# A change to a kernel

A Trainium2 kernel in Tile for eight cores. Each change is traced through the code before it is run; then its result is given, and at the end why.

## The inputs

From the reference program:

~~~python
D_MODEL = 2048
BATCH = 1
SEQ = 512
DEPTH = 1
GRID_W = 64
ROPE_THETA = 10000.0
Q_BLOCK = 128
RMS_EPS = 1e-6
MLA_HEADS = 8
MLA_Q_RANK = 512
MLA_KV_RANK = 256
MLA_NOPE_DIM = 128
MLA_ROPE_DIM = 64
MLA_V_DIM = 128
GQA_HEADS = 8
GQA_KV_HEADS = 2
GQA_HEAD_DIM = 128
GQA_GROUP = GQA_HEADS // GQA_KV_HEADS
N_EXPERTS = 16
EC_CAPACITY = 2
EXPERT_FF = 1024
IN_WIDTHS = (
    MLA_Q_RANK,
    MLA_KV_RANK,
    MLA_ROPE_DIM,
    GQA_HEADS * GQA_HEAD_DIM,
    GQA_KV_HEADS * GQA_HEAD_DIM,
    GQA_KV_HEADS * GQA_HEAD_DIM,
    D_MODEL,
    D_MODEL,
)
IN_COLS = sum(IN_WIDTHS)
IN_SPLITS = tuple(int(s) for s in np.cumsum(IN_WIDTHS)[:-1])
kernel_name = "hybrid_mla_gqa_axial_ec_moe_encoder"
_drawn_inputs = setup_float32
def setup_float32(seed: int = 0) -> dict:
    key = jax.random.key(0)
    ks = jax.random.split(key, 24)
    f32 = jnp.float32
    L = DEPTH
    def w(k, shape, fan_in):
        return jax.random.normal(k, shape, f32) * (fan_in ** -0.5)
    def gain(k, shape):
        return 1.0 + 0.02 * jax.random.normal(k, shape, f32)
    return {
        "x": jax.random.normal(ks[0], (BATCH, SEQ, D_MODEL), f32),
        "c": jax.random.normal(ks[1], (BATCH, D_MODEL), f32),
        "w_ada": w(ks[2], (L, D_MODEL, 6 * D_MODEL), D_MODEL),
        "b_ada": 0.02 * jax.random.normal(ks[3], (L, 6 * D_MODEL), f32),
        "g_mix": gain(ks[4], (L, D_MODEL)),
        "w_in": w(ks[5], (L, D_MODEL, IN_COLS), D_MODEL),
        "g_cq": gain(ks[6], (L, MLA_Q_RANK)),
        "g_ckv": gain(ks[7], (L, MLA_KV_RANK)),
        "w_uq": w(ks[8], (L, MLA_Q_RANK, MLA_HEADS * (MLA_NOPE_DIM + MLA_ROPE_DIM)), MLA_Q_RANK),
        "w_ukv": w(ks[9], (L, MLA_KV_RANK, MLA_HEADS * (MLA_NOPE_DIM + MLA_V_DIM)), MLA_KV_RANK),
        "g_qn": gain(ks[10], (L, GQA_HEAD_DIM)),
        "g_kn": gain(ks[11], (L, GQA_HEAD_DIM)),
        "w_br_a": w(ks[12], (L, MLA_HEADS * MLA_V_DIM, D_MODEL), MLA_HEADS * MLA_V_DIM),
        "w_br_b": w(ks[13], (L, GQA_HEADS * GQA_HEAD_DIM, D_MODEL), GQA_HEADS * GQA_HEAD_DIM),
        "w_out": w(ks[14], (L, D_MODEL, D_MODEL), D_MODEL),
        "g_ffn": gain(ks[15], (L, D_MODEL)),
        "w_router": w(ks[16], (L, D_MODEL, N_EXPERTS), D_MODEL),
        "w_e_gate": w(ks[17], (L, N_EXPERTS, D_MODEL, EXPERT_FF), D_MODEL),
        "w_e_up": w(ks[18], (L, N_EXPERTS, D_MODEL, EXPERT_FF), D_MODEL),
        "w_e_down": w(ks[19], (L, N_EXPERTS, EXPERT_FF, D_MODEL), EXPERT_FF),
        "g_final": gain(ks[20], (D_MODEL,)),
    }
def setup_float32(seed=0):
    import zlib
    import numpy as np
    out = dict(_drawn_inputs(seed))
    spreads = {}
    factors = {'g_mix': 6.085,
     'g_cq': 8.0,
     'g_ckv': 8.0,
     'g_qn': 8.0,
     'g_kn': 7.905,
     'g_ffn': 2.917,
     'g_final': 2.875}
    for name, (base, spread) in spreads.items():
        noise = np.random.default_rng([zlib.crc32(name.encode()), seed]).standard_normal(out[name].shape)
        drawn = base * np.exp(spread * noise) if base else spread * noise
        out[name] = __import__('jax').numpy.asarray(drawn.astype(out[name].dtype))
    for name, factor in factors.items():
        out[name] = (out[name] * factor).astype(out[name].dtype)
    return out
def setup_inputs():
    return {k: jnp.asarray(v).astype(jnp.bfloat16) for k, v in setup_float32(0).items()}
~~~

## The kernel

This version passes the check below. Parts that the changes do not touch are left out, as marked.

~~~python
import numpy as np
import concourse.bass as bass
from concourse import mybir
BF = mybir.dt.bfloat16
F16 = mybir.dt.float16
F32 = mybir.dt.float32
AF = mybir.ActivationFunctionType
OP = mybir.AluOpType
AX = mybir.AxisListType
EIGHT = ("core_a", "core_b", "hbm")
GROUPS = [list(range(8))]
EPS = 1e-6
def input_shard_spec():
    return {
        "g_cq": (None, EIGHT),
        "g_ckv": (None, EIGHT),
        "w_e_gate": (None, EIGHT, None, None),
        "w_e_up": (None, EIGHT, None, None),
        "w_e_down": (None, EIGHT, None, None),
    }
def _tables():
    t = np.arange(512)
    f = (10000.0 ** (-np.arange(32, dtype=np.float32) / 32)).astype(np.float32)
    def ang(pos):
        return pos.astype(np.float32)[:, None] * f[None, :]
    a1, ar, ac = ang(t), ang(t // 64), ang(t % 64)
    tab = np.stack(
        [np.cos(ar), np.cos(ac), np.sin(ar), np.sin(ac), np.cos(a1), np.sin(a1)], 1
    )
    return np.ascontiguousarray(
        tab.reshape(4, 128, 192).transpose(1, 0, 2).astype(np.float32)
    )
def _consts():
    i = np.arange(128)
    pair = np.zeros((128, 128), np.float32)
    pair[i, i] = 1
    pair[i, (i + 64) % 128] = 1
    tri = (i[None, :] < i[:, None]).astype(np.float32)
    iota = np.tile(np.arange(64, dtype=np.float32)[None], (128, 1))
    ind = np.zeros((128, 2), np.float32)
    ind[0:64, 0] = 1
    ind[64:96, 1] = 1
    return np.concatenate([pair, tri, iota, ind], 1)
def kernel(tc, ins, outs):
    nc = tc.nc
    out = outs[0][0]
    pid = nc.sync.partition_id()
    vpid = nc.vector.partition_id()
    tabs_d = nc.inline_tensor(_tables(), name="rope_tabs")
    idn_d = nc.inline_tensor(np.eye(128, dtype=np.float32), name="idn_tab")
    cst_d = nc.inline_tensor(_consts(), name="cst_tab")
    from contextlib import ExitStack
    es = ExitStack()
    with es:
# ... lines 55 to 57 left out
        def ps(dtype=F32, tag="ps"):
            return pp.tile(
                [128, 512 if dtype == F32 else 1024], dtype, tag=tag, bufs=6 if tag == "ps" else 2, name=tag
            )
        uid = [0]
        def wt(shape, dtype, tag=None, bufs=1):
            uid[0] += 1
            nm = f"{tag or 't'}_{uid[0]}"
            return cpool.tile(shape, dtype, tag=tag or nm, bufs=bufs, name=nm)
        def at(kb, shape, dtype):
            uid[0] += 1
            nm = f"ar{kb}_{uid[0]}".replace(".", "p")
            return arena.tile(shape, dtype, tag=nm, bufs=1, name=nm, offset=int(kb * 1024))
        def act(o, i, func=AF.Copy, **kw):
            return nc.scalar.activation(o, i, func, **kw)
        def vts(o, i, s1, op0, s2=None, op1=None, eng=None, **kw):
            e = eng or nc.vector
            if op1 is None:
                return e.tensor_scalar(o, i, s1, None, op0, **kw)
            return e.tensor_scalar(o, i, s1, s2, op0, op1, **kw)
        def vtt(o, a, b, op, eng=None):
            return (eng or nc.vector).tensor_tensor(o, a, b, op)
        def vstt(o, a, s, b, op0, op1, **kw):
            return nc.vector.scalar_tensor_tensor(o, a, s, b, op0, op1, **kw)
        mm = nc.tensor.matmul
        tr = nc.tensor.transpose
        chain = []
        SYNC = mybir.DependencyInfo(
            mybir.DependencyClass.Sync, mybir.DependencyReason.DATA
        )
        def wload(o, i, k=3, free=False):
            d = nc.sync.dma_start(out=o, in_=i)
            if free:
                return d
            if k and len(chain) >= k:
                tc.add_manual_dep(d.ins, chain[-k].ins.name, SYNC, reason="throttle")
            chain.append(d)
            return d
        def group(dsts):
            return tc.collective(replica_groups=GROUPS, shared_outs=[d[:] for d in dsts], sems=len(dsts))
        def send(cc, j, pairs, **kw):
            inc = 0
            for d, s in pairs:
                inc += cc.remote_dma_broadcast_einops(d, s, remote_sem=cc.sems[j], **kw)
            cc.wait_inc(cc.sems[j], inc, acquire=[d for d, _ in pairs])
        AG = dict(repeat="R p f -> S p R f")
        def rstd_pow(o, ss, scale):
            vts(o, ss, scale, OP.mult, EPS, OP.add)
            nc.gpsimd.tensor_tensor(o, o, mhalf[:, 0 : o.shape[1]], OP.pow)
        idn = wt([128, 128], F32)
        mhalf = wt([128, 16], F32)
        nc.gpsimd.memset(mhalf[:], -0.5)
        xbf = at(0, [128, 4, 2048], BF)
        xr = ins["x"][0].rearrange("(t p) c -> t p c", p=128)
        rows = wt([128, 128], BF)
        for a, b, nm in ((0, 16, "c"), (16, 112, "b_ada"), (112, 128, "g_mix")):
            wload(rows[a:b], ins[nm][0].rearrange("(t p) -> t p", p=128), free=True)
        nc.scalar.dma_start(out=idn[:], in_=idn_d[:, :])
        for t in range(4):
            wload(xbf[:, t], xr[t], k=0)
        wada1 = at(16, [128, 16, 2, 256], BF)
        wadar = ins["w_ada"][0].rearrange("(t p) c -> p t c", p=128)
        for kk in range(2):
            for j in range(2):
                wload(
                    wada1[:, kk * 8 : kk * 8 + 8, j],
                    wadar[:, kk * 8 : kk * 8 + 8, bass.ds(pid * 256 + j * 2048, 256)],
                    k=0,
                )
        wz = at(160, [128, 16, 264], BF)
        wv = at(168.25, [128, 16, 128], BF)
        winr = ins["w_in"][0].rearrange("(t p) c -> p t c", p=128)
        kvh = pid // 4
        for kk in range(2):
            s = slice(kk * 8, kk * 8 + 8)
            wload(wz[:, s, 96:224], winr[:, s, bass.ds(pid * 128 + 832, 128)], k=2)
            wload(wz[:, s, 0:64], winr[:, s, bass.ds(pid * 64, 64)], k=2)
            wload(wz[:, s, 64:96], winr[:, s, bass.ds(pid * 32 + 512, 32)], k=2)
            wload(wz[:, s, 224:232], winr[:, s, bass.ds(pid * 8 + 768, 8)], k=2)
            wload(wz[:, s, 232:264], winr[:, s, bass.ds(pid * 32 + 1856, 32)], k=2)
        tabs = at(176, [128, 4, 6, 32], F32)
        wload(tabs[:].rearrange("p t a f -> p t (a f)"), tabs_d[:, :, :], k=2)
        gqk = wt([128, 2, 128], BF)
        wload(gqk[:, 0], ins["g_qn"].broadcast_to([128, 128]), free=True)
        wload(gqk[:, 1], ins["g_kn"].broadcast_to([128, 128]), free=True)
        gA = wt([96, 1], BF)
        wload(gA[0:64], ins["g_cq"].rearrange("a b -> b a"), free=True)
        wload(gA[64:96], ins["g_ckv"].rearrange("a b -> b a"), free=True)
        cst = wt([128, 322], F32)
        wload(cst[:], cst_d[:, :], free=True)
        pairt, tri, iota, ind = cst[:, 0:128], cst[:, 128:256], cst[:, 256:320], cst[0:96, 320:322]
        wload(wv[:], winr[:, :, bass.ds(kvh * 128 + 2112, 128)], k=2)
        wuq = at(172.5, [128, 4, 192], BF)
        wukv = at(174, [128, 2, 256], BF)
        for s in range(4):
            wload(
                wuq[:, s],
                ins["w_uq"][0].rearrange("(R s p) c -> s R p c", R=8, s=4)[s][
                    :, :, bass.ds(pid * 192, 192)
                ],
                k=2,
            )
        for s in range(2):
            wload(
                wukv[:, s],
                ins["w_ukv"][0].rearrange("(R s p) c -> s R p c", R=8, s=2)[s][
                    :, :, bass.ds(pid * 256, 256)
                ],
                k=2,
            )
        wada2 = at(32, [128, 4, 16, 256], BF)
        for j in range(4):
            for kk in range(2):
                s = slice(kk * 8, kk * 8 + 8)
                wload(wada2[:, j, s], wadar[:, s, bass.ds(pid * 256 + (2 + j) * 2048, 256)])
        wg = at(64, [128, 16, 512], BF)
        for j in range(2):
            for kk in range(2):
                s = slice(kk * 8, kk * 8 + 8)
                wload(
                    wg[:, s, j * 256 : (j + 1) * 256],
                    winr[:, s, bass.ds(pid * 256 + 2368 + j * 2048, 256)],
                )
        wrt = wt([128, 16, 16], BF)
# ... lines 182 to 211 left out
        wzero = wt([128, 512], BF)
        nc.gpsimd.memset(wzero[:], 0.0)
        pw = ps(tag="pg")
        for _ in range(16):
# ... lines 216 to 224 left out
        scf = wt([128, 16], F32)
        vstt(scf[:], th[:], 1.0, cols[:, 0:16], OP.add, OP.mult)
        vts(scf[:], scf[:], 0.5, OP.mult)
        sc2 = wt([128, 16, 2], F16)
        nc.vector.tensor_copy(sc2[:, :, 0], scf[:])
        vtt(sc2[:, :, 1], scf[:], sc2[:, :, 0], OP.subtract)
        b3 = cols[:].rearrange("p (s t) -> p s t", t=16)
        idh = wt([128, 128], F16)
        nc.vector.tensor_copy(idh[:], idn[:])
        rstdx = wt([128, 4], F32)
        jk = at(112, [128, 2048], BF)
        xnT = at(128, [128, 16, 512], F32)
        for t in range(4):
            r = rstdx[:, t : t + 1]
            act(jk[:], xbf[:, t], AF.Square, accum_out=r)
            rstd_pow(r, r, 1.0 / 2048)
            dgh = wt([128, 128], BF, tag="dgh", bufs=2)
            dgl = wt([128, 128], BF, tag="dgl", bufs=2)
            vts(dgh[:], idn[:], r, OP.mult)
            vstt(dgl[:], idn[:], r, dgh[:], OP.mult, OP.subtract)
            for g in range(4):
                p = ps()
                for j in range(4):
                    k = g * 4 + j
                    for i, d in enumerate((dgh, dgl)):
                        mm(
                            p[:, j * 128 : (j + 1) * 128],
                            lhsT=xbf[:, t, k * 128 : (k + 1) * 128],
                            rhs=d[:],
                            start=i == 0,
# ... lines 255 to 263 left out
        def modcols(w, o, tag="ps"):
            p = ps(tag=tag)
            for ct in range(2):
                for k in range(16):
                    mm(
                        p[:, ct * 2 : ct * 2 + 2],
                        lhsT=w(k, ct),
                        rhs=sc2[:, k],
                        start=k == 0,
                        stop=k == 15,
                    )
            nc.vector.tensor_reduce(o, p[:, 0:4].rearrange("p (c h) -> p c h", h=2), AX.X, OP.add)
        mall = wt([128, 8, 4], F32)
        with group([mall]) as cc:
            for j in range(2):
                modcols(lambda k, ct: wada1[:, k, j, ct * 128 : (ct + 1) * 128], mown[:, j * 2 : j * 2 + 2])
            send(cc, 0, [(mall[:], mown[:])], **AG)
        shc = wt([128, 16], F32)
        ac = wt([128, 16], F32)
        mv = mall[:].rearrange("p r (j c) -> p j r c", j=2)
        vtt(shc[:].rearrange("p (r c) -> p r c", c=2), mv[:, 0], b3[:, 1].rearrange("p (r c) -> p r c", c=2), OP.add)
        vtt(ac[:].rearrange("p (r c) -> p r c", c=2), mv[:, 1], b3[:, 2].rearrange("p (r c) -> p r c", c=2), OP.add)
        vstt(ac[:], ac[:], 1.0, b3[:, 7], OP.add, OP.mult)
        gneg = at(175, [128, 2, 128], F32)
        vts(gneg[:], gqk[:], -1.0, OP.mult, eng=nc.gpsimd)
        T1 = [at(182 + 2 * j, [128, 4, 128], F32) for j in range(2)]
        T2 = [at(186 + 2 * j, [128, 4, 128], F32) for j in range(2)]
        for j in range(2):
            for h in range(2):
                v = lambda a: a.rearrange("p t (a h f) -> p t a h f", a=2, h=2)[:, :, :, h]
                g = lambda a, hh: a[:, j].rearrange("p (a h f) -> p a h f", a=2, h=2)[:, :, hh].unsqueeze(1).broadcast_to([128, 4, 2, 32])
                vtt(v(T1[j][:]), tabs[:, :, 0:2], g(gqk, h), OP.mult, eng=nc.gpsimd)
# ... lines 296 to 301 left out
        lat = es_lat.enter_context(group([cqT, ckvT, ssall, kall]))
# ... lines 303 to 333 left out
        for t in range(4):
            (act if t % 2 else nc.vector.tensor_copy)(qk[0][:, t], zp[t][:, 0:128])
        pss = ps()
        for t in range(4):
            mm(pss[:, t * 2 : t * 2 + 2], lhsT=sq[:, t * 128 : (t + 1) * 128], rhs=ind, start=True, stop=True)
        ssm = wt([128, 8], F32)
        nc.vector.tensor_copy(ssm[:], pss[:, 0:8])
        am = amine[:].rearrange("p a b -> p (a b)")
        send(lat, 0, [(cqT[:], am[0:64])], repeat="R (s p) f -> S (R p) s f", sizes=dict(s=4, p=16))
        send(lat, 1, [(ckvT[:], am[64:96])], repeat="R (s p) f -> S (R p) s f", sizes=dict(s=2, p=16))
        send(lat, 2, [(ssall[:], ssm[:])], **AG)
        send(lat, 3, [(kall[:], kko[:].rearrange("p a b -> p (a b)"))], **AG)
        es_lat.close()
        GU = []
        def gu_load(e, hf):
            for nm in ("w_e_gate", "w_e_up"):
                r = ins[nm][0, e].rearrange("(t p) c -> p t c", p=128)
                w = at(16 * len(GU), [128, 16, 512], BF)
                for i in range(4):
                    wload(w[:, i * 4 : i * 4 + 4], r[:, i * 4 : i * 4 + 4, hf * 512 : (hf + 1) * 512])
                GU.append(w)
        DN = []
        DSLOT = [160, 168, 128, 136, 0, 8, 16, 24]
        def dn_load(c):
            for e in range(2):
                r = ins["w_e_down"][0, e].rearrange("(t p) (h j c) -> p t h j c", p=128, h=2, j=4)
                w = at(DSLOT[len(DN)], [128, 8, 2, 256], BF)
                for h in range(2):
                    wload(w[:, :, h], r[:, :, h, c])
                DN.append(w)
        vh = at(153, [128, 4, 128], F16)
        va = at(154, [128, 4, 128], F16)
        sg = at(149, [128, 4, 512], F16)
        def gate(m):
            p = ps(tag="pg")
            for k in range(16):
                mm(p[:], lhsT=wg[:, k, m * 128 : (m + 1) * 128], rhs=hhi[:, k], start=k == 0, stop=k == 15)
                if k % 4 == 3 and k < 15:
                    yield
            act(sg[:, m], p[:], AF.Tanh, scale=0.5)
            yield
        def vproj():
            p = ps(tag="pg")
# ... lines 377 to 389 left out
        def modrest():
            for j in range(4):
                modcols(lambda k, ct: wada2[:, j, k, ct * 128 : (ct + 1) * 128], mc[:, j], tag="pg")
                yield
        def chain_of(*gens):
            for g in gens:
                yield from g
        filler = chain_of(vproj(), modrest(), gate(0), gate(1), gate(2), gate(3))
        def fill(n):
            for _ in range(n):
                if next(filler, 0) is None:
                    continue
        fill(4)
        def halves(z, h):
            return z.rearrange("p (x h f) -> p x h f", h=2, f=32)[:, :, h]
        def rope_big(j, rows_scale=None):
            rt2 = at(190, [128, 512], F32)
            tmq = at(192, [128, 512], F32)
            z = qk[j][:].rearrange("p t f -> p (t f)")
            t2 = T2[j][:].rearrange("p t f -> p (t f)")
            for h in range(2):
                vtt(halves(rt2[:], h), halves(z, 1 - h), halves(t2, h), OP.mult, eng=nc.gpsimd)
            vtt(tmq[:], z, T1[j][:].rearrange("p t f -> p (t f)"), OP.mult)
            vtt(z, tmq[:], rt2[:], OP.add)
        def sumsq(j, o):
            jq = at(192, [128, 4, 128], F32)
            act(jq[:].rearrange("p t f -> p (t f)"), qk[j][:].rearrange("p t f -> p (t f)"), AF.Square)
            nc.vector.tensor_reduce(o, jq[:], AX.X, OP.add)
        SPL = dict(qh=112, kh=114, qnh=116, knh=118, qrh=120, krh=122)
        def split(src, n, name):
            d = at(SPL[name], [n, 2, 512], F16)
            act(d[:, 0], src[0:n, :])
            vtt(d[:, 1], src[0:n, :], d[:, 0], OP.subtract)
            return d
# ... lines 424 to 540 left out
        att = es_att.enter_context(group([oaall, oball]))
        def scores(hd, t):
            pairs, scale = heads[hd][0:2]
            S = ps()
# ... lines 545 to 563 left out
        def ptrans(hd, t, pe, dg):
            pt = ps()
            for k in range(4):
                mm(pt[:, k * 128 : (k + 1) * 128], lhsT=pe[:, k * 128 : (k + 1) * 128], rhs=dg[:], start=True, stop=True)
            dst = PTs[hd][:, :, t * 128 : (t + 1) * 128]
            s = pt[:].rearrange("p (k q) -> p k q", k=4)
            if t % 2:
                act(dst, s)
            else:
                nc.vector.tensor_copy(dst, s)
        def finish_head(hd):
            _, _, v, oT, oall = heads[hd]
            o = ps()
            for k in range(4):
                mm(o[:], lhsT=v[:, k], rhs=PTs[hd][:, k], start=k == 0, stop=k == 3)
            act(oT[:], o[:])
            send(att, hd, [(oall[:], oT[:])], **AG)
        units = [(hd, t) for hd in range(2) for t in range(4)]
        prev = None
        for u in units:
            cur = (u, scores(*u))
# ... lines 585 to 587 left out
                if prev[0] == (0, 3):
                    finish_head(0)
            prev = cur
        fill(2)
        ptrans(*prev[0], *prev[1])
        finish_head(1)
        es_att.close()
        fill(100)
        gu_load(1, 0)
        for j, s in enumerate((3, 4, 5, 6)):
            vtt(mc[:, j], mc[:, j], b3[:, s, bass.ds(vpid * 2, 2)], OP.add)
        m24 = wt([128, 2, 2], F32)
        nc.vector.tensor_copy(m24[:, 0], mc[:, 1])
        nc.vector.tensor_copy(m24[:, 1], mc[:, 3])
        m24a = wt([128, 8, 4], F32)
        es_m = ExitStack()
        mall2 = [at(112 + 8 * m, [128, 8, 512], F16) for m in range(2)]
        mrg = es_m.enter_context(group([m24a, *mall2]))
        send(mrg, 0, [(m24a[:], m24[:].rearrange("p a b -> p (a b)"))], **AG)
        rv2 = wt([128, 2, 2], F32)
        vts(rv2[:, 0], mc[:, 0], 0.5, OP.mult)
        vstt(rv2[:, 1], mc[:, 2], 1.0, gffn_own[:], OP.add, OP.mult)
        prow = ps(tag="pg")
        for j in range(2):
            for ct in range(2):
                mm(prow[:, j * 256 + ct * 128 : j * 256 + (ct + 1) * 128], lhsT=rv2[:, j, ct : ct + 1].broadcast_to([128, 128]), rhs=idn[:], start=True, stop=True)
        mrow = at(182, [128, 2, 256], F32)
        nc.vector.tensor_copy(mrow[:].rearrange("p a b -> p (a b)"), prow[:])
        sh2 = wt([128, 16], F32)
        gt2c = wt([128, 16], F32)
        nc.vector.tensor_copy(sh2[:].rearrange("p (r c) -> p r c", c=2), m24a[:, :, 0:2])
        nc.vector.tensor_copy(gt2c[:].rearrange("p (r c) -> p r c", c=2), m24a[:, :, 2:4])
        wrf = at(184, [128, 16, 16], F32)
        nc.gpsimd.tensor_copy(wrf[:], wrt[:])
        wrf_own = wt([128, 2, 16], F32)
        nc.gpsimd.tensor_copy(wrf_own[:], wrt_own[:])
        xown = at(186, [128, 4, 256], BF)
        wload(xown[:], ins["x"][0][:, bass.ds(pid * 256, 256)].rearrange("(t p) c -> p t c", p=128))
        srs = wt([128, 4], F32)
        vts(srs[:], rstdx[:], 1.0, OP.min)
        pab = [[ps(), ps()] for _ in range(2)]
        for br, oall in ((0, oaall), (1, oball)):
            for m in range(2):
                for R in range(8):
                    mm(pab[br][m][:], lhsT=wbr[:, br, R, m * 128 : (m + 1) * 128], rhs=oall[:, R], start=R == 0, stop=R == 7)
        for m in range(2):
            t1 = at(176, [128, 512], F32)
            vstt(t1[:], sg[:, m], 1.0, pab[0][m][:], OP.add, OP.mult)
            t2 = at(178, [128, 512], F32)
            vstt(t2[:], sg[:, 2 + m], 1.0, pab[1][m][:], OP.add, OP.mult)
            mo = at(180 + m, [128, 512], F16)
            vtt(mo[:], t1[:], t2[:], OP.add)
            send(mrg, 1 + m, [(mall2[m][:], mo[:])], **AG)
        es_m.close()
        p = ps()
        for k in range(16):
            mm(p[:, 0:16], lhsT=sh2[:, k : k + 1].broadcast_to([128, 128]), rhs=wrf[:, k], start=k == 0, stop=k == 15)
        shr = wt([128, 16], F32)
        nc.vector.tensor_copy(shr[:], p[:, 0:16])
        gt2 = at(188, [128, 2048], F16)
        for g in range(4):
            p = ps()
            for j in range(4):
                k = g * 4 + j
                mm(p[:, j * 128 : (j + 1) * 128], lhsT=gt2c[:, k : k + 1].broadcast_to([128, 128]), rhs=idn[:], start=True, stop=True)
            act(gt2[:, g * 512 : (g + 1) * 512], p[:])
        x1 = at(160, [128, 4, 256], F32)
        x1g = at(164, [128, 4, 256], F32)
        x1h = at(168, [128, 4, 256], F16)
# ... lines 657 to 659 left out
        lga = at(172, [128, 8, 68], F32)
        x1s = at(145, [64, 8, 256], F32)
        es_x = ExitStack()
        xc = es_x.enter_context(group([lga, xall, x1s]))
# ... lines 664 to 674 left out
        for t in range(4):
            vtt(x1[:, t], po[t][:, 0:256], mrow[:, 0], OP.mult)
            vtt(x1[:, t], x1[:, t], xown[:, t], OP.add)
            vtt(x1g[:, t], x1[:, t], mrow[:, 1], OP.mult)
            act(jx[:], x1[:, t], AF.Square, accum_out=lgo[:, t, 16:17])
            pt = ps(tag="pg")
            for j in range(2):
                tr(pt[:, j * 128 : (j + 1) * 128], x1g[:, t, j * 128 : (j + 1) * 128], idn[:])
            xgT = at(170 + t % 2, [128, 256], F32)
            act(xgT[:], pt[:, 0:256])
            pl = ps()
            for j in range(2):
                mm(pl[:, 0:16], lhsT=xgT[:, j * 128 : (j + 1) * 128], rhs=wrf_own[:, j], start=j == 0, stop=j == 1)
            nc.vector.tensor_copy(lgo[:, t, 0:16], pl[:, 0:16])
            act(x1h[:, t], x1g[:, t], AF.Copy, scale=srs[:, t : t + 1])
        send(xc, 0, [(lga[:], lgo[:].rearrange("p a b -> p (a b)"))], **AG)
        send(xc, 1, [(xall[:], x1h[:].rearrange("p a b -> p (a b)"))], **AG)
        send(xc, 2, [(x1s[:], x1[:])], rearrange="R (S p) t c -> S (t p) R c", sizes=dict(p=16))
        es_x.close()
        gu_load(1, 1)
        lgs = wt([128, 4, 17], F32)
        nc.vector.tensor_reduce(lgs[:].rearrange("p a b -> p (a b)"), lga[:].rearrange("p r c -> p c r"), AX.X, OP.add)
        r2 = wt([128, 4], F32)
        vts(r2[:], lgs[:, :, 16], 1.0 / 2048, OP.mult, EPS, OP.add)
        nc.gpsimd.tensor_tensor(r2[:], r2[:], mhalf[:, 0:4], OP.pow)
        lg = wt([128, 4, 16], F32)
        vtt(lg[:], lgs[:, :, 0:16], r2[:].unsqueeze(2).broadcast_to([128, 4, 16]), OP.mult)
        vtt(lg[:], lg[:], shr[:].unsqueeze(1).broadcast_to([128, 4, 16]), OP.add)
        lm = wt([128, 4], F32)
        nc.vector.tensor_reduce(lm[:], lg[:], AX.X, OP.max)
        vtt(lg[:], lg[:], lm[:].unsqueeze(2).broadcast_to([128, 4, 16]), OP.subtract)
        act(lg[:], lg[:], AF.Exp)
        ls = wt([128, 4], F32)
        nc.vector.tensor_reduce(ls[:], lg[:], AX.X, OP.add)
        nc.vector.reciprocal(ls[:], ls[:])
        aff = wt([128, 4, 2], F32)
        vtt(aff[:], lg[:, :, bass.ds(vpid * 2, 2)], ls[:].unsqueeze(2).broadcast_to([128, 4, 2]), OP.mult)
        rsr = wt([128, 4], F32)
        nc.vector.reciprocal(rsr[:], srs[:])
        vtt(rsr[:], rsr[:], r2[:], OP.mult)
        cnt = wt([128, 4, 2, 3], F32)
        nc.gpsimd.memset(cnt[:], 0.0)
        jc = at(144, [128, 512], F16)
        for e in range(2):
            prw = ps()
            for t in range(4):
                mm(prw[:, t * 128 : (t + 1) * 128], lhsT=aff[:, t, e : e + 1].broadcast_to([128, 128]), rhs=idn[:], start=True, stop=True)
            pr_ = prw
            prw = at((186, 192)[e], [128, 512], F32)
            act(prw[:], pr_[:])
            for t in range(4):
                a = aff[:, t, e : e + 1]
                q = t * 128
                if t:
                    vts(jc[:, 0:q], prw[:, 0:q], a, OP.is_ge, 0.0, OP.add, accum_out=cnt[:, t, e, 0:1])
                vts(jc[:, q:512], prw[:, q:512], a, OP.is_gt, 0.0, OP.add, accum_out=cnt[:, t, e, 1:2])
                vstt(jc[:, q : q + 128], prw[:, q : q + 128], a, tri, OP.is_equal, OP.mult, accum_out=cnt[:, t, e, 2:3])
        x1t = at(182, [128, 4, 256], F32)
        for h in range(2):
            nc.sync.dma_start(out=x1t[h * 64 : (h + 1) * 64], in_=x1s[:, h * 4 : h * 4 + 4])
        dn_load(0)
        rank = wt([128, 4, 2], F32)
        nc.vector.tensor_reduce(rank[:], cnt[:], AX.X, OP.add)
        S1 = at(153, [128, 4, 128], F16)
        S2 = at(154, [128, 4, 128], F16)
        for t in range(4):
            for e in range(2):
                vts(S1[:, t, e * 64 : (e + 1) * 64], iota, rank[:, t, e : e + 1], OP.is_equal, rsr[:, t : t + 1], OP.mult)
        for t in range(4):
            for e in range(2):
                vts(S2[:, t, e * 64 : (e + 1) * 64], iota, rank[:, t, e : e + 1], OP.is_equal, aff[:, t, e : e + 1], OP.mult, eng=nc.gpsimd)
        xg = at(178, [128, 16, 128], F16)
        for g in range(4):
            p = ps()
            for j in range(4):
                d = g * 4 + j
                for t in range(4):
                    c0 = t * 256 + (d % 2) * 128
                    mm(
                        p[:, j * 128 : (j + 1) * 128],
                        lhsT=xall[:, d // 2, c0 : c0 + 128],
                        rhs=S1[:, t],
                        start=t == 0,
                        stop=t == 3,
                    )
            for j in range(4):
                d = g * 4 + j
                if j % 2:
                    act(xg[:, d], p[:, j * 128 : (j + 1) * 128], AF.Identity, bias=sh2[:, d : d + 1])
                else:
                    vts(xg[:, d], p[:, j * 128 : (j + 1) * 128], sh2[:, d : d + 1], OP.add)
        dn_load(1)
        acts = []
        for e in range(2):
            atl = at(156 + e, [128, 8, 64], F16)
            for hf in range(2):
                gv, uv = GU[e * 4 + hf * 2], GU[e * 4 + hf * 2 + 1]
                pg, pu = ps(), ps()
                for w, p in ((gv, pg), (uv, pu)):
                    for f in range(4):
                        for d in range(16):
                            mm(
                                p[:, f * 64 : (f + 1) * 64],
                                lhsT=w[:, d, f * 128 : (f + 1) * 128],
# ... lines 779 to 795 left out
        gfin = at(72, [128, 1024], BF)
        gfr = ins["g_final"].rearrange("(o h c) -> o h c", o=1, h=2)
        for h in range(2):
            wload(gfin[h * 64 : (h + 1) * 64], gfr[:, h].broadcast_to([64, 1024]), free=True)
        gt2v = gt2[:].rearrange("p (h i c) -> p h i c", h=2, i=4)
        xo = at(68, [128, 1024], F32)
        ssf = wt([128, 4], F32)
        x1v = x1t[:].rearrange("p r c -> p (r c)")
        rvs = [at(48 + 4 * c, [128, 8, 256], F16) for c in range(4)]
        es_r = ExitStack()
        rsc = es_r.enter_context(group(rvs))
        for c in range(4):
            p = ps()
            for e in range(2):
                for f in range(8):
                    mm(
                        p[e * 64 : (e + 1) * 64, :],
                        lhsT=acts[e][:, f],
                        rhs=DN[2 * c + e][:, f],
                        start=f == 0,
                        stop=f == 7,
                    )
            y = at(176 + c % 2, [128, 512], F16)
            vtt(y[:].rearrange("p (h c) -> p h c", h=2), p[:].rearrange("p (h c) -> p h c", h=2), gt2v[:, :, c], OP.mult)
            part = at(144 + 4 * (c % 2), [128, 2, 4, 256], F16)
            for t in range(4):
                p = ps()
                mm(p[:], lhsT=S2T[:, t * 128 : (t + 1) * 128], rhs=y[:], start=True, stop=True)
                dst = part[:, :, t]
                s = p[:].rearrange("p (h c) -> p h c", h=2)
                if t % 2:
                    act(dst, s)
                else:
                    nc.vector.tensor_copy(dst, s)
            send(
                rsc,
                c,
                [(rvs[c][h * 64 : (h + 1) * 64], part[:, h]) for h in range(2)],
                rearrange="R (S p) t c -> S (t p) R c",
                sizes=dict(p=16),
            )
        es_r.close()
        fall = at(80, [128, 8, 1024], BF)
        es_f = ExitStack()
        fc = es_f.enter_context(group([fall]))
        for c in range(4):
            pr = ps(tag="pg")
            for R in range(8):
                mm(pr[:, 0:256], lhsT=idh[:], rhs=rvs[c][:, R], start=R == 0, stop=R == 7)
            cs = slice(c * 256, (c + 1) * 256)
            vtt(xo[:, cs], pr[:, 0:256], x1v[:, cs], OP.add)
            act(jx[:], xo[:, cs], AF.Square, accum_out=ssf[:, c : c + 1])
        sst2 = wt([128, 1], F32)
        nc.vector.tensor_reduce(sst2[:], ssf[:], AX.X, OP.add)
        p = ps()
        mm(p[:, 0:1], lhsT=pairt, rhs=sst2[:], start=True, stop=True)
        rf = wt([128, 1], F32)
        rstd_pow(rf[:], p[:, 0:1], 1.0 / 2048)
        fo = at(64, [128, 1024], BF)
        vstt(fo[:], xo[:], rf[:], gfin[:], OP.mult, OP.mult)
        send(fc, 0, [(fall[:], fo[:])], **AG)
        es_f.close()
        ov = out.rearrange("(t s p) (h c) -> h t p s c", t=4, s=8, h=2)
        for h in range(2):
            for t in range(4):
                q = h * 64 + t * 16
                (nc.sync, nc.scalar)[t % 2].dma_start(out=ov[h, t], in_=fall[q : q + 16])
~~~

## The check

Each version is built for the chip and then run in the instruction-level simulator with its race detector on. The run must end, and the outputs must be finite and agree with the reference within bounds. A version can fail by a data race, a semaphore race, a deadlock, NaN or inf, wrong values, a read of memory that it has not written, or a refusal by the build. The simulator fills memory that was never written with NaN and refuses most reads of bytes that still belong to an earlier tile. Tile gives a tile its slot at its first write; tiles of one tag take their slots in the order in which the code first writes them, while other ready work may be reordered; a deadlock over slots is found when the kernel is built.

## Change 1, to the kernel above

~~~diff
--- before.py
+++ after.py
@@ -35,7 +35,7 @@
     pair = np.zeros((128, 128), np.float32)
     pair[i, i] = 1
     pair[i, (i + 64) % 128] = 1
-    tri = (i[None, :] < i[:, None]).astype(np.float32)
+    tri = (i[None, :] > i[:, None]).astype(np.float32)
     iota = np.tile(np.arange(64, dtype=np.float32)[None], (128, 1))
     ind = np.zeros((128, 2), np.float32)
     ind[0:64, 0] = 1
@@ -85,21 +85,36 @@
         SYNC = mybir.DependencyInfo(
             mybir.DependencyClass.Sync, mybir.DependencyReason.DATA
         )
-        def wload(o, i, k=3, free=False):
+        def nbytes(ap):
+            n = 2
+            for d in ap.shape:
+                n *= d
+            return n
+        def wload(o, i, k=1250000, free=False, after=None):
             d = nc.sync.dma_start(out=o, in_=i)
-            if free:
-                return d
-            if k and len(chain) >= k:
-                tc.add_manual_dep(d.ins, chain[-k].ins.name, SYNC, reason="throttle")
-            chain.append(d)
+            n = nbytes(o)
+            if after is not None:
+                tc.add_manual_dep(d.ins, after.ins.name, SYNC, reason="order")
+            if not free:
+                left = k - n
+                for p, m in reversed(chain):
+                    left -= m
+                    if left < 0:
+                        tc.add_manual_dep(d.ins, p.ins.name, SYNC, reason="throttle")
+                        break
+            chain.append((d, n))
             return d
         def group(dsts):
             return tc.collective(replica_groups=GROUPS, shared_outs=[d[:] for d in dsts], sems=len(dsts))
+        pend = {}
         def send(cc, j, pairs, **kw):
             inc = 0
             for d, s in pairs:
                 inc += cc.remote_dma_broadcast_einops(d, s, remote_sem=cc.sems[j], **kw)
-            cc.wait_inc(cc.sems[j], inc, acquire=[d for d, _ in pairs])
+            pend.setdefault(id(cc), []).append((j, inc, [d for d, _ in pairs]))
+        def settle(cc):
+            for j, inc, ds in pend.pop(id(cc)):
+                cc.wait_inc(cc.sems[j], inc, acquire=ds)
         AG = dict(repeat="R p f -> S p R f")
         def rstd_pow(o, ss, scale):
             vts(o, ss, scale, OP.mult, EPS, OP.add)
@@ -114,7 +129,7 @@
             wload(rows[a:b], ins[nm][0].rearrange("(t p) -> t p", p=128), free=True)
         nc.scalar.dma_start(out=idn[:], in_=idn_d[:, :])
         for t in range(4):
-            wload(xbf[:, t], xr[t], k=0)
+            wload(xbf[:, t], xr[t], free=True)
         wada1 = at(16, [128, 16, 2, 256], BF)
         wadar = ins["w_ada"][0].rearrange("(t p) c -> p t c", p=128)
         for kk in range(2):
@@ -122,7 +137,7 @@
                 wload(
                     wada1[:, kk * 8 : kk * 8 + 8, j],
                     wadar[:, kk * 8 : kk * 8 + 8, bass.ds(pid * 256 + j * 2048, 256)],
-                    k=0,
+                    free=True,
                 )
         wz = at(160, [128, 16, 264], BF)
         wv = at(168.25, [128, 16, 128], BF)
@@ -130,13 +145,13 @@
         kvh = pid // 4
         for kk in range(2):
             s = slice(kk * 8, kk * 8 + 8)
-            wload(wz[:, s, 96:224], winr[:, s, bass.ds(pid * 128 + 832, 128)], k=2)
-            wload(wz[:, s, 0:64], winr[:, s, bass.ds(pid * 64, 64)], k=2)
-            wload(wz[:, s, 64:96], winr[:, s, bass.ds(pid * 32 + 512, 32)], k=2)
-            wload(wz[:, s, 224:232], winr[:, s, bass.ds(pid * 8 + 768, 8)], k=2)
-            wload(wz[:, s, 232:264], winr[:, s, bass.ds(pid * 32 + 1856, 32)], k=2)
+            wload(wz[:, s, 96:224], winr[:, s, bass.ds(pid * 128 + 832, 128)])
+            wload(wz[:, s, 0:64], winr[:, s, bass.ds(pid * 64, 64)])
+            wload(wz[:, s, 64:96], winr[:, s, bass.ds(pid * 32 + 512, 32)])
+            wload(wz[:, s, 224:232], winr[:, s, bass.ds(pid * 8 + 768, 8)])
+            wload(wz[:, s, 232:264], winr[:, s, bass.ds(pid * 32 + 1856, 32)])
         tabs = at(176, [128, 4, 6, 32], F32)
-        wload(tabs[:].rearrange("p t a f -> p t (a f)"), tabs_d[:, :, :], k=2)
+        wload(tabs[:].rearrange("p t a f -> p t (a f)"), tabs_d[:, :, :])
         gqk = wt([128, 2, 128], BF)
         wload(gqk[:, 0], ins["g_qn"].broadcast_to([128, 128]), free=True)
         wload(gqk[:, 1], ins["g_kn"].broadcast_to([128, 128]), free=True)
@@ -146,7 +161,7 @@
         cst = wt([128, 322], F32)
         wload(cst[:], cst_d[:, :], free=True)
         pairt, tri, iota, ind = cst[:, 0:128], cst[:, 128:256], cst[:, 256:320], cst[0:96, 320:322]
-        wload(wv[:], winr[:, :, bass.ds(kvh * 128 + 2112, 128)], k=2)
+        wload(wv[:], winr[:, :, bass.ds(kvh * 128 + 2112, 128)])
         wuq = at(172.5, [128, 4, 192], BF)
         wukv = at(174, [128, 2, 256], BF)
         for s in range(4):
@@ -155,7 +170,6 @@
                 ins["w_uq"][0].rearrange("(R s p) c -> s R p c", R=8, s=4)[s][
                     :, :, bass.ds(pid * 192, 192)
                 ],
-                k=2,
             )
         for s in range(2):
             wload(
@@ -163,7 +177,6 @@
                 ins["w_ukv"][0].rearrange("(R s p) c -> s R p c", R=8, s=2)[s][
                     :, :, bass.ds(pid * 256, 256)
                 ],
-                k=2,
             )
         wada2 = at(32, [128, 4, 16, 256], BF)
         for j in range(4):
@@ -235,8 +248,9 @@
         jk = at(112, [128, 2048], BF)
         xnT = at(128, [128, 16, 512], F32)
         for t in range(4):
+            act(jk[:], xbf[:, t], AF.Square, accum_out=rstdx[:, t : t + 1])
+        for t in range(4):
             r = rstdx[:, t : t + 1]
-            act(jk[:], xbf[:, t], AF.Square, accum_out=r)
             rstd_pow(r, r, 1.0 / 2048)
             dgh = wt([128, 128], BF, tag="dgh", bufs=2)
             dgl = wt([128, 128], BF, tag="dgl", bufs=2)
@@ -278,6 +292,7 @@
             for j in range(2):
                 modcols(lambda k, ct: wada1[:, k, j, ct * 128 : (ct + 1) * 128], mown[:, j * 2 : j * 2 + 2])
             send(cc, 0, [(mall[:], mown[:])], **AG)
+            settle(cc)
         shc = wt([128, 16], F32)
         ac = wt([128, 16], F32)
         mv = mall[:].rearrange("p r (j c) -> p j r c", j=2)
@@ -343,14 +358,15 @@
         send(lat, 1, [(ckvT[:], am[64:96])], repeat="R (s p) f -> S (R p) s f", sizes=dict(s=2, p=16))
         send(lat, 2, [(ssall[:], ssm[:])], **AG)
         send(lat, 3, [(kall[:], kko[:].rearrange("p a b -> p (a b)"))], **AG)
+        settle(lat)
         es_lat.close()
         GU = []
-        def gu_load(e, hf):
+        def gu_load(e, hf, after=None):
             for nm in ("w_e_gate", "w_e_up"):
                 r = ins[nm][0, e].rearrange("(t p) c -> p t c", p=128)
                 w = at(16 * len(GU), [128, 16, 512], BF)
                 for i in range(4):
-                    wload(w[:, i * 4 : i * 4 + 4], r[:, i * 4 : i * 4 + 4, hf * 512 : (hf + 1) * 512])
+                    wload(w[:, i * 4 : i * 4 + 4], r[:, i * 4 : i * 4 + 4, hf * 512 : (hf + 1) * 512], after=after)
                 GU.append(w)
         DN = []
         DSLOT = [160, 168, 128, 136, 0, 8, 16, 24]
@@ -591,6 +607,7 @@
         fill(2)
         ptrans(*prev[0], *prev[1])
         finish_head(1)
+        settle(att)
         es_att.close()
         fill(100)
         gu_load(1, 0)
@@ -638,6 +655,7 @@
             mo = at(180 + m, [128, 512], F16)
             vtt(mo[:], t1[:], t2[:], OP.add)
             send(mrg, 1 + m, [(mall2[m][:], mo[:])], **AG)
+        settle(mrg)
         es_m.close()
         p = ps()
         for k in range(16):
@@ -686,17 +704,22 @@
             for j in range(2):
                 mm(pl[:, 0:16], lhsT=xgT[:, j * 128 : (j + 1) * 128], rhs=wrf_own[:, j], start=j == 0, stop=j == 1)
             nc.vector.tensor_copy(lgo[:, t, 0:16], pl[:, 0:16])
-            act(x1h[:, t], x1g[:, t], AF.Copy, scale=srs[:, t : t + 1])
+            x1_last = act(x1h[:, t], x1g[:, t], AF.Copy, scale=srs[:, t : t + 1])
         send(xc, 0, [(lga[:], lgo[:].rearrange("p a b -> p (a b)"))], **AG)
         send(xc, 1, [(xall[:], x1h[:].rearrange("p a b -> p (a b)"))], **AG)
         send(xc, 2, [(x1s[:], x1[:])], rearrange="R (S p) t c -> S (t p) R c", sizes=dict(p=16))
+        settle(xc)
         es_x.close()
-        gu_load(1, 1)
+        gu_load(1, 1, after=x1_last)
+        pw = ps(tag="pg")
+        for _ in range(20):
+            mm(pw[:], lhsT=wzero[:, 0:128], rhs=wzero[:], start=True, stop=True)
         lgs = wt([128, 4, 17], F32)
+        r2 = wt([128, 4], F32)
+        lgv = lga[:].rearrange("p r (t c) -> p t c r", c=17)
+        nc.vector.tensor_reduce(r2[:], lgv[:, :, 16], AX.X, OP.add)
+        rstd_pow(r2[:], r2[:], 1.0 / 2048)
         nc.vector.tensor_reduce(lgs[:].rearrange("p a b -> p (a b)"), lga[:].rearrange("p r c -> p c r"), AX.X, OP.add)
-        r2 = wt([128, 4], F32)
-        vts(r2[:], lgs[:, :, 16], 1.0 / 2048, OP.mult, EPS, OP.add)
-        nc.gpsimd.tensor_tensor(r2[:], r2[:], mhalf[:, 0:4], OP.pow)
         lg = wt([128, 4, 16], F32)
         vtt(lg[:], lgs[:, :, 0:16], r2[:].unsqueeze(2).broadcast_to([128, 4, 16]), OP.mult)
         vtt(lg[:], lg[:], shr[:].unsqueeze(1).broadcast_to([128, 4, 16]), OP.add)
@@ -712,37 +735,48 @@
         rsr = wt([128, 4], F32)
         nc.vector.reciprocal(rsr[:], srs[:])
         vtt(rsr[:], rsr[:], r2[:], OP.mult)
-        cnt = wt([128, 4, 2, 3], F32)
-        nc.gpsimd.memset(cnt[:], 0.0)
-        jc = at(144, [128, 512], F16)
+        one = wt([128, 1], F16)
+        nc.vector.memset(one[:], 1.0)
+        rank = wt([128, 4, 2], F32)
         for e in range(2):
             prw = ps()
             for t in range(4):
                 mm(prw[:, t * 128 : (t + 1) * 128], lhsT=aff[:, t, e : e + 1].broadcast_to([128, 128]), rhs=idn[:], start=True, stop=True)
-            pr_ = prw
-            prw = at((186, 192)[e], [128, 512], F32)
-            act(prw[:], pr_[:])
+            row = at((186, 192)[e], [128, 512], F32)
+            act(row[:], prw[:])
+            G = at(160 + 5 * e, [128, 4, 640], F16)
+            for u in range(4):
+                a = aff[:, u, e : e + 1]
+                q = u * 128
+                vts(G[:, u, 0 : q + 128], row[:, 0 : q + 128], a, OP.is_lt)
+                if u < 3:
+                    vts(G[:, u, q + 128 : 512], row[:, q + 128 : 512], a, OP.is_le)
+                vstt(G[:, u, 512:640], row[:, q : q + 128], a, tri, OP.is_equal, OP.mult)
+            prk = ps(tag="pg")
             for t in range(4):
-                a = aff[:, t, e : e + 1]
-                q = t * 128
-                if t:
-                    vts(jc[:, 0:q], prw[:, 0:q], a, OP.is_ge, 0.0, OP.add, accum_out=cnt[:, t, e, 0:1])
-                vts(jc[:, q:512], prw[:, q:512], a, OP.is_gt, 0.0, OP.add, accum_out=cnt[:, t, e, 1:2])
-                vstt(jc[:, q : q + 128], prw[:, q : q + 128], a, tri, OP.is_equal, OP.mult, accum_out=cnt[:, t, e, 2:3])
+                for u in range(4):
+                    mm(prk[:, t : t + 1], lhsT=G[:, u, t * 128 : (t + 1) * 128], rhs=one[:], start=u == 0, stop=False)
+                mm(prk[:, t : t + 1], lhsT=G[:, t, 512:640], rhs=one[:], start=False, stop=True)
+            nc.vector.tensor_copy(rank[:, :, e], prk[:, 0:4])
         x1t = at(182, [128, 4, 256], F32)
         for h in range(2):
             nc.sync.dma_start(out=x1t[h * 64 : (h + 1) * 64], in_=x1s[:, h * 4 : h * 4 + 4])
         dn_load(0)
-        rank = wt([128, 4, 2], F32)
-        nc.vector.tensor_reduce(rank[:], cnt[:], AX.X, OP.add)
         S1 = at(153, [128, 4, 128], F16)
         S2 = at(154, [128, 4, 128], F16)
-        for t in range(4):
-            for e in range(2):
-                vts(S1[:, t, e * 64 : (e + 1) * 64], iota, rank[:, t, e : e + 1], OP.is_equal, rsr[:, t : t + 1], OP.mult)
-        for t in range(4):
-            for e in range(2):
-                vts(S2[:, t, e * 64 : (e + 1) * 64], iota, rank[:, t, e : e + 1], OP.is_equal, aff[:, t, e : e + 1], OP.mult, eng=nc.gpsimd)
+        b8 = lambda a: a.unsqueeze(2).broadcast_to([128, 8, 64])
+        oneh = at(144, [128, 4, 128], F16)
+        vtt(
+            oneh[:].rearrange("p t (e s) -> p (t e) s", e=2),
+            iota.unsqueeze(1).broadcast_to([128, 8, 64]),
+            b8(rank[:].rearrange("p t e -> p (t e)")),
+            OP.is_equal,
+        )
+        for t in range(4):
+            if t < 2:
+                vts(S1[:, t], oneh[:, t], rsr[:, t : t + 1], OP.mult)
+            else:
+                act(S1[:, t], oneh[:, t], AF.Copy, scale=rsr[:, t : t + 1])
         xg = at(178, [128, 16, 128], F16)
         for g in range(4):
             p = ps()
@@ -763,6 +797,9 @@
                     act(xg[:, d], p[:, j * 128 : (j + 1) * 128], AF.Identity, bias=sh2[:, d : d + 1])
                 else:
                     vts(xg[:, d], p[:, j * 128 : (j + 1) * 128], sh2[:, d : d + 1], OP.add)
+        for t in range(4):
+            for e in range(2):
+                act(S2[:, t, e * 64 : (e + 1) * 64], oneh[:, t, e * 64 : (e + 1) * 64], AF.Copy, scale=aff[:, t, e : e + 1])
         dn_load(1)
         acts = []
         for e in range(2):
@@ -804,7 +841,7 @@
         rvs = [at(48 + 4 * c, [128, 8, 256], F16) for c in range(4)]
         es_r = ExitStack()
         rsc = es_r.enter_context(group(rvs))
-        for c in range(4):
+        def down(c):
             p = ps()
             for e in range(2):
                 for f in range(8):
@@ -815,8 +852,14 @@
                         start=f == 0,
                         stop=f == 7,
                     )
+            return p
+        pd = down(0)
+        for c in range(4):
+            p = pd
             y = at(176 + c % 2, [128, 512], F16)
             vtt(y[:].rearrange("p (h c) -> p h c", h=2), p[:].rearrange("p (h c) -> p h c", h=2), gt2v[:, :, c], OP.mult)
+            if c < 3:
+                pd = down(c + 1)
             part = at(144 + 4 * (c % 2), [128, 2, 4, 256], F16)
             for t in range(4):
                 p = ps()
@@ -834,6 +877,7 @@
                 rearrange="R (S p) t c -> S (t p) R c",
                 sizes=dict(p=16),
             )
+        settle(rsc)
         es_r.close()
         fall = at(80, [128, 8, 1024], BF)
         es_f = ExitStack()
@@ -854,6 +898,7 @@
         fo = at(64, [128, 1024], BF)
         vstt(fo[:], xo[:], rf[:], gfin[:], OP.mult, OP.mult)
         send(fc, 0, [(fall[:], fo[:])], **AG)
+        settle(fc)
         es_f.close()
         ov = out.rearrange("(t s p) (h c) -> h t p s c", t=4, s=8, h=2)
         for h in range(2):
~~~

### Trace

1. The hunks, in order.
 - `tri` flips from column < row to column > row.
 - `wload` throttles by bytes: `chain` holds `(d, n)`, and `after` is added.
 - `send` only appends to `pend`; the waits move to `settle`, called for `cc`, `lat`, `att`, `mrg`, `xc`, `rsc` and `fc`.
 - Early loads drop `k=2` or `k=0`.
 - The four Square activations are hoisted above the dgh/dgl loop.
 - `gu_load(1, 1, after=x1_last)`; 20 dummy matmuls go into `pw` (tag "pg").
 - `r2` is reduced from `lgv`.
 - Rank is rebuilt with `G` (arena 160 and 165), `one`, and `prk` (tag "pg").
 - `oneh` sits at 144; S1 is on Vector and Scalar; S2 moves after `xg`.
 - `down(c)` is issued one trip ahead.

2. `wload`. `n = nbytes(o)`; for a `wz` piece [128, 8, 128] that is 2·128·8·128 = 262144. `left = 1250000 - 262144 = 987856`, then each earlier entry is subtracted newest first until the sum goes below zero, and one dependency is added on that entry. With an empty `chain` the loop adds nothing. Every edge points to an instruction traced earlier, so these edges alone close no cycle. `x1_last` is bound in trip t=3, before `gu_load(1, 1, after=x1_last)`. A remaining `k=` in left-out lines would only throttle harder. Harmless.

3. Square hoist. `jk` is rewritten four times on one engine, and each `accum_out` has its own column `rstdx[:, t : t + 1]`, then read by `rstd_pow(r, r, ...)`. Tile orders these by access.

4. The moved waits. The old line `cc.wait_inc(cc.sems[j], inc, acquire=[d for d, _ in pairs])` stood inside each `send`, so any later reader of `d` came behind it. Each group needs its first reader compared with its `settle`.
 - `cc`: `mall` is read by `mv` after the block; `settle(cc)` is inside it.
 - `lat`: four sends, then `settle(lat)`, then `es_lat.close()`; nothing reads `cqT`, `ckvT`, `ssall` or `kall` in between.
 - `att`: `finish_head(0)` and `finish_head(1)` send; `settle(att)` follows; `oaall` is read in the `pab` loop later.
 - `xc`: `settle(xc)` directly follows the three sends; `lga`, `xall` and `x1s` are read later.
 - `rsc`: `rvs[c]` is read after `settle(rsc)`. `fc`: `fall` is read after `settle(fc)`.

5. `mrg`. `send(mrg, 0, [(m24a[:], ...)])` now leaves only `(0, inc, [m24a])` in `pend`. Traced next are the `rv2` lines, `prow`, `mrow`, and then
 `nc.vector.tensor_copy(sh2[:]..., m24a[:, :, 0:2])` and
 `nc.vector.tensor_copy(gt2c[:]..., m24a[:, :, 2:4])`.
 Only afterwards come `pab`, the two sends `1 + m`, and `settle(mrg)`. Is there any other line that makes these copies wait for the eight cores? `m24a = wt([128, 8, 4], F32)` has no local engine write. Its slots R=0..7 are filled by the other cores' broadcasts, and the only count of their arrival is `mrg.sems[0]`, waited on only in `settle`. A local completion of this core's own send, even if it held the copy, says nothing of the other cores' writes. So nothing closes it: the Vector read of `m24a` and the remote writes of the same bytes are unordered.

6. Consequence. The copies need nothing from the later sends, so they can run before the remote rows land. On a chip they could take stale or partial rows into `sh2`, which feeds `shr` and the bias of `xg`, and into `gt2c`, which feeds `gt2`. On a lucky schedule the values could be right, but the two accesses still have no ordering, which the race detector judges.

7. Remaining places. Dummy matmuls: `wzero` is written by the early memset; `pw` takes one of two "pg" slots behind the released `pt` tiles. `r2`: `lgv` is "p r (t c) -> p t c r"; column 16 over r gives [128, 4], written before `rstd_pow`. `o` is SBUF, so GpSimd is legal there.

8. Rank. For source u, partition i, target column j, `G` is `row < a` for columns 0..q+127 and `row <= a` for later blocks. For u=0: is_lt over 0..127, is_le over 128..511. For u=3: is_lt over all 512. Ties to an earlier source in another block thus count one, and ties inside the block count through `tri` with column > row, that is, source earlier than target. This equals the old count. All 640 columns that `prk` reads are written.

9. `prk`. For column t: `start` at u=0, then three adds and the tie matmul. The Trainium skill's PSUM page says a start clears the bits of the whole bank but keeps the data; the groups run one after another, so finished columns survive. Both operands are F16 and the counts are at most 511.

10. Space of `G`: 4·640·2 = 5120 bytes, so 160–165 and 165–170. These lie over `x1`, `x1g` and `x1h`, whose last readers, the `xc` sends, are traced earlier. `dn_load(0)` at 160 and 168 is traced after the `prk` matmuls. `oneh` is 1 KiB at 144, ending where `x1s` starts at 145, and `part` at 144 is traced after S2 read it.

11. `down`. Tag "ps" has 6 slots: `down(0)`, `down(1)`, then four `p`. `down(2)` takes a slot freed by `y`'s read of `down(0)`. No deadlock. The loop in printed lines loads no `DN`, so all eight entries exist before it, as `DN[2 * c + e]` for c=3 already required.

12. Weighing. One fault is found: `m24a` is read ahead of the only wait for its remote writes. It is independent of schedule as a missing order; a complaint about an unwritten read is a lesser possibility. The forecast is a data race on `m24a`, between the Vector copies and the incoming broadcasts.

Verdict before the run: it fails with a data race (chance of passing: 5 in 100).

### Result

The version failed with a data race.

~~~text
concourse.bass_interp.WorkerRaceCondition: Worker process crashed during simulation: 2 (exit code 1), 3 (exit code 1), 4 (exit code 1), 5 (exit code 1), 8 (exit code 1)
Worker 2 raised bass_rust.RaceCondition: Multi-core race on t_167_1459: prior op issued by core 1, current op issued by core 1 (detected on core 1)
READ(t_167_1459) without proper synchronization with prior op WRITE(t_167_1459) that updates collective_7_88 to 2, but this READ only waited on collective_7_88 >= 0.
Prior Instruction I-1464 :  PL RemoteDMABroadcastHostgenTriggerAnt wait:S[monotonic_255]>=R[Pool_monotonic_255_cnt] out=[dt.float32@t_167_1459_set:[[32, 128], [1, 32]]] in=[dt.float32@t_166_1456_set:[[4, 128], [1, 4]]] contiguous_bytes=16 remote_sem=108 remote_sem_name=collective_7_88 local_sem_update=SyncUpdate(sync_type='semaphore', id=124, ant_name='DMAHOSTGEN3_88', update_mode='sem-add-imm', update_value=16, update_reg=None) src_stride_d=0 src_stride_i=262144 src_stride_j=0 dst_stride_s=16 dst_stride_i=262144 dst_stride_j=0 dim_i=128 dim_j=1 dst_shared=False cce=0 cce_dtype=0 replica_group [cut]
Current Instruction I-1477 : DVE TensorCopy wait:S[DMAHOSTGEN3_88]>=48 out=[dt.float32@t_172_1475_set:[[16, 128], [1, 16]]] in=[dt.float32@t_167_1459_set:[[32, 128], [4, 8], [1, 2]]]  update:S[DVE_88]++1 layer=timed_kernel
Prior Instruction Traceback:
File "kernel.py", line 623, in kernel
send(mrg, 0, [(m24a[:], m24[:].rearrange("p a b -> p (a b)"))], **AG)
File "kernel.py", line 113, in send
inc += cc.remote_dma_broadcast_einops(d, s, remote_sem=cc.sems[j], **kw)
~~~

## Trying a fix

Steps 5 and 6 found this. I-1464 is the `m24a` broadcast at line 623, raising `collective_7_88` to 2. I-1477, the DVE copy into `sh2`, waited on that semaphore for 0 only. Its `DMAHOSTGEN3_88` wait gives no arrival. Slot 0 must be declared before both copies.

~~~diff
--- before.py
+++ after.py
@@ -622,4 +622,5 @@
         mrg = es_m.enter_context(group([m24a, *mall2]))
         send(mrg, 0, [(m24a[:], m24[:].rearrange("p a b -> p (a b)"))], **AG)
+        settle(mrg)
         rv2 = wt([128, 2, 2], F32)
         vts(rv2[:, 0], mc[:, 0], 0.5, OP.mult)
~~~

`settle(mrg)` pops slot 0 and declares its wait, so both copies of `m24a` come behind the full count of 16. The two `mall2` sends make a new list, which the later `settle(mrg)` pops; no slot is declared twice. The declaration holds no engine. What remains is a fault later in the run that this race hid, in the new rank, `oneh` or `down` code; the counts and spaces traced there hold. Chance of passing: 88 in 100.

The patched version passed the check.

The run confirms that declaring slot 0 of `mrg` before both copies ends the race and that no second fault fails this check; it was not run on a chip. The patch cures the fault. It gives up the deferral for this one slot, and both Vector copies again wait for its count, as in the passing kernel. The printed lines show no other read before its `settle`. The new rank code, `oneh` and `down` passed only together.

## Why change 1 failed

The deciding rule is how `wait_inc` works: by default it executes nothing, holds no engine and makes this core's later reads and writes of the `acquire=` buffers wait. A buffer read before the declaration therefore gets no wait from it.

In the passing kernel the same copies stood behind the `wait_inc` inside `send`, so both took the count of slot 0.

On a chip the harm is real: the read has no wait for the other cores' rows, and the Trainium skill's DMA page says data has landed only once the full completion count has arrived. Stale rows could enter `sh2` and `gt2c`; that is not run.

The trace in hindsight. The forecast was right. Step 5 decided it. One clause of that step is too wide: slots R=0..7 of `m24a` are not all filled by the other cores' broadcasts, since one of the eight rows comes from this core's own broadcast, and that is the write the message names. Its order too needs the count of `mrg.sems[0]`.

Step 10 is false in one detail: the `xc` sends read `lgo`, `x1h` and `x1`, not `x1g`. The last reader of `x1g` is `act(x1h[:, t], x1g[:, t], AF.Copy, ...)`, which is also traced before `G`, so the step's conclusion stands. Recounted: 2·128·8·128 = 262144, 1250000 − 262144 = 987856, and 4·640·2 = 5120 bytes.

The doubt in step 6, stale or partial rows, stays not run because the race came first. The trace names no second fault; the patched version keeps the `G` ranks, the lookahead in `down` and the byte throttle, and passes.

To carry over. When the waits of a collective are moved from each send to one later point, list every read and write of each received buffer by this core between its send and that point. Any such access has lost that wait, because a declared count binds only later accesses, and it races with the incoming writes unless something else orders it.
